# A change to a kernel

A Trainium2 kernel in Tile. Each change is traced through the code before it is run; then its result is given, and at the end why.

## The inputs

From the reference program:

~~~python
D_MODEL = 2048
BATCH = 1
SEQ = 256
DEPTH = 1
CHUNK = 64
NORM_EPS = 1e-6
GDN_HEADS = 8
GDN_HEAD_DIM = 128
GDN_WIDTH = GDN_HEADS * GDN_HEAD_DIM
GDN_CONV = 4
ATT_HEADS = 8
ATT_HEAD_DIM = 128
ATT_WIDTH = ATT_HEADS * ATT_HEAD_DIM
ATT_LEFT_CHUNKS = 8
BAND = (ATT_LEFT_CHUNKS + 1) * CHUNK
REL_MAX = 256
REL_SIZE = REL_MAX + CHUNK
D_FF = 5504
IN_SPLIT = (GDN_WIDTH, GDN_WIDTH, GDN_WIDTH, GDN_WIDTH, GDN_HEADS, GDN_HEADS,
            ATT_WIDTH, ATT_WIDTH, ATT_WIDTH, D_MODEL, D_MODEL)
IN_WIDTH = sum(IN_SPLIT)
kernel_name = "hybrid_gdn_chunkattn_macaron_block"
_drawn_inputs = setup_inputs
def setup_inputs(seed: int = 0) -> dict:
    key = jax.random.key(seed)
    ks = jax.random.split(key, 24)
    f32 = jnp.float32
    L = DEPTH
    nrm = lambda k, shape, fan_in: jax.random.normal(k, shape, f32) * (fan_in ** -0.5)
    gain = lambda k, shape: 1.0 + 0.02 * jax.random.normal(k, shape, f32)
    dt = jnp.exp(jax.random.uniform(ks[8], (L, GDN_HEADS), f32, math.log(1e-3), math.log(1e-1)))
    return {
        "x": jax.random.normal(ks[0], (BATCH, SEQ, D_MODEL), f32),
        "ffn1_norm": gain(ks[1], (L, D_MODEL)),
        "ffn1_w_gate": nrm(ks[2], (L, D_MODEL, D_FF), D_MODEL),
        "ffn1_w_up": nrm(ks[3], (L, D_MODEL, D_FF), D_MODEL),
        "ffn1_w_down": nrm(ks[4], (L, D_FF, D_MODEL), D_FF),
        "mix_norm": gain(ks[5], (L, D_MODEL)),
        "w_in": nrm(ks[6], (L, D_MODEL, IN_WIDTH), D_MODEL),
        "gdn_conv": nrm(ks[7], (L, GDN_CONV, 3 * GDN_WIDTH), GDN_CONV),
        "gdn_A_log": jnp.log(jax.random.uniform(ks[9], (L, GDN_HEADS), f32, 1.0, 16.0)),
        "gdn_dt_bias": dt + jnp.log(-jnp.expm1(-dt)),
        "gdn_out_norm": gain(ks[10], (L, GDN_HEAD_DIM)),
        "att_q_norm": gain(ks[11], (L, ATT_HEAD_DIM)),
        "att_k_norm": gain(ks[12], (L, ATT_HEAD_DIM)),
        "att_rel_bias": 0.1 * jax.random.normal(ks[13], (L, ATT_HEADS, REL_SIZE), f32),
        "w_branch_gdn": nrm(ks[14], (L, GDN_WIDTH, D_MODEL), GDN_WIDTH),
        "w_branch_att": nrm(ks[15], (L, ATT_WIDTH, D_MODEL), ATT_WIDTH),
        "w_out": nrm(ks[16], (L, D_MODEL, D_MODEL), D_MODEL),
        "ffn2_norm": gain(ks[17], (L, D_MODEL)),
        "ffn2_w_gate": nrm(ks[18], (L, D_MODEL, D_FF), D_MODEL),
        "ffn2_w_up": nrm(ks[19], (L, D_MODEL, D_FF), D_MODEL),
        "ffn2_w_down": nrm(ks[20], (L, D_FF, D_MODEL), D_FF),
    }
def setup_inputs(seed=0):
    import zlib
    import numpy as np
    out = dict(_drawn_inputs(seed))
    spreads = {}
    factors = {'ffn1_norm': 5.903,
     'mix_norm': 5.132,
     'gdn_out_norm': 8.0,
     'att_q_norm': 8.0,
     'att_k_norm': 8.0,
     'att_rel_bias': 29.238,
     'ffn2_norm': 22.304}
    for name, (base, spread) in spreads.items():
        noise = np.random.default_rng([zlib.crc32(name.encode()), seed]).standard_normal(out[name].shape)
        drawn = base * np.exp(spread * noise) if base else spread * noise
        out[name] = __import__('jax').numpy.asarray(drawn.astype(out[name].dtype))
    for name, factor in factors.items():
        out[name] = (out[name] * factor).astype(out[name].dtype)
    return out
~~~

## The kernel

This version passes the check below. Parts that the changes do not touch are left out, as marked.

~~~python
from collections import deque
from contextlib import ExitStack
from itertools import chain
import numpy as np
import concourse.bass as bass
import concourse.tile as tile
from concourse import mybir
from concourse._compat import with_exitstack
F32 = mybir.dt.float32
F32R = mybir.dt.float32r
AF = mybir.ActivationFunctionType
ALU = mybir.AluOpType
AX = mybir.AxisListType
P = 128
T = 256
D = 2048
KD = D // P
FF = 5504
KF = FF // P
H = 8
W = H * P
EPS = 1e-6
BIG = 1e30
NB = 22
FAST = (0, 2, 5)
CHUNKS = ((0, 4), (4, 8), (8, 11))
B32 = 32
ZG = (352, 352, 336)
@with_exitstack
def block_kernel(ctx: ExitStack, tc: tile.TileContext, a: dict, out: bass.AP):
    nc = tc.nc
    PS = bass.MemoryType.PSUM
    cp = ctx.enter_context(tc.tile_pool(name="const", bufs=1))
    hp = ctx.enter_context(tc.tile_pool(name="heap", bufs=NB))
    tp = ctx.enter_context(tc.tile_pool(name="tmp", bufs=2))
    sp = ctx.enter_context(tc.tile_pool(name="small", bufs=1))
    dp = ctx.enter_context(tc.tile_pool(name="dram", bufs=1, space=bass.MemoryType.DRAM))
    accp = ctx.enter_context(tc.tile_pool(name="acc", bufs=4, space=PS))
    corep = ctx.enter_context(tc.tile_pool(name="core", bufs=4, space=PS))
    def heap(shape, dt, name):
        return hp.tile(shape, dt, tag="h", name=name)
    def acc_bank(name):
        return accp.tile([P, 512], F32, tag="acc", name=name)
    def core_bank(name):
        return corep.tile([P, 512], F32, tag="core", name=name)
    def f32(ap):
        return ap.bitcast(F32)
    vec = cp.tile([P, a["vec"].shape[1]], F32, name="vec")
    nc.sync.dma_start(vec, a["vec"])
    warm = cp.tile([P, 1], F32, name="warm")
# ... lines 51 to 53 left out
    xd = [[dp.tile([P, 512], F32, name=f"xd{d}{t}") for t in range(2)] for d in range(4)]
    def load_x(k, n):
        nc.sync.dma_start(xT[k // 8][:, k % 8 : k % 8 + n, :], a["x"][:, k : k + n, :])
    cst = cp.tile([P, 6, P], F32, name="cst")
    ident, upper, lower, m_lo, m_up, ones = (cst[:, i, :] for i in range(6))
    hd = cp.tile([P, 2, H], F32, name="hd")
    vcol = lambda i: vec[:, i : i + 1]
    V_N = (0, KD, 2 * KD)
    V_CONV = 3 * KD
    V_QN, V_KN, V_ON = (V_CONV + 96 + i for i in range(3))
    def rsqrt(dst, v, n, nm):
        s = tp.tile([P, 32], F32, name=f"rs_s{nm}", tag="su", bufs=4)[:, :n]
        r = tp.tile([P, 32], F32, name=f"rs_r{nm}", tag="su", bufs=4)[:, :n]
        nc.scalar.activation(s, v, AF.Sqrt)
        nc.vector.reciprocal(r, s)
        nc.vector.tensor_mul(s, r, r)
        nc.vector.tensor_mul(s, s, v)
        nc.vector.tensor_scalar(s, s, -0.5, 1.5, op0=ALU.mult, op1=ALU.add)
        nc.vector.tensor_mul(dst, r, s)
    later = deque()
    def after(n, fn):
        later.append([n, fn])
    def tick():
        for job in later:
            job[0] -= 1
        while later and later[0][0] <= 0:
            later.popleft()[1]()
    def flush():
        while later:
            later.popleft()[1]()
    def split_to(hi, lo, src):
        nc.scalar.copy(hi, src)
        nc.vector.tensor_sub(lo, src, f32(hi))
    def turn(src, n, name):
        for c0 in range(0, n, 2):
            ps = core_bank(f"{name}_{c0}")
            m = min(2, n - c0)
            for c in range(m):
                for t in range(2):
                    nc.tensor.transpose(
                        ps[:, c * T + t * P : c * T + (t + 1) * P], src(t)[:, (c0 + c) * P : (c0 + c + 1) * P], ident
                    )
            yield c0, m, ps[:, : m * T].rearrange("p (c t) -> p c t", c=m)
    class Xr:
        def __init__(self, nm, wi, fast=()):
            self.nm, self.wi, self.fast = nm, wi, fast
            self.blk, self.half = {}, None
            self.acc = sp.tile([P, 2, 4], F32, name=f"ssq{nm}", tag="ssq", bufs=2)
            self.rn = sp.tile([P, 2], F32, name=f"rn{nm}", tag="rn", bufs=2)
        def place(self, j):
            if j in self.fast:
                self.blk[j] = heap([P, 2, 8, P], F32R, f"xf{self.nm}_{j}")
            elif self.half is None:
                self.half = heap([P, 2, 2, 4, P], F32R, f"xr{self.nm}_{j}")
                self.blk[j] = self.half[:, 0]
            else:
                self.blk[j], self.half = self.half[:, 1], None
            return self.blk[j]
        def w(self, j, i):
            return vcol(V_N[self.wi] + 2 * j + i)
        def plain(self, j, src):
            b = self.place(j)
            for i in range(2):
                hi, lo = (b[:, s, 2 * i : 2 * i + 2, :].rearrange("p t x -> p (t x)") for s in range(2))
                nc.scalar.activation(hi, src(i), AF.Copy, scale=self.w(j, i))
                nc.vector.scalar_tensor_tensor(lo, src(i), self.w(j, i), f32(hi), op0=ALU.mult, op1=ALU.subtract)
        def sums(self, a, s):
            nc.vector.tensor_add(s[:, 0], a[:, 1], a[:, 3])
            nc.vector.tensor_sub(s[:, 1], s[:, 0], a[:, 0])
            nc.vector.tensor_sub(s[:, 2], a[:, 0], a[:, 1])
            nc.vector.tensor_sub(s[:, 3], a[:, 2], s[:, 1])
        def scale(self, j, src, a):
            for i in range(2):
                nc.scalar.activation(
                    a[:, 2 * i : 2 * i + 2, :].rearrange("p t x -> p (t x)"), src(i), AF.Copy, scale=self.w(j, i)
                )
        def more(self, j, src, blocks=slice(4, 8)):
            a, s = (wide(f"x{x}{self.nm}{j}").rearrange("p (b x) -> p b x", x=P) for x in "as")
            self.scale(j, src, a)
            self.sums(a, s)
            for b, v in ((0, a), (4, s)):
                if b >= blocks.start:
                    split_to(self.blk[j][:, 0, b : b + 4], self.blk[j][:, 1, b : b + 4], v)
        def add(self, j, src):
            if j in self.fast:
                self.place(j)
                self.more(j, src, slice(0, 8))
            else:
                self.plain(j, src)
        def turn(self, g, xs):
            for c0, m, ps in turn(lambda t: xs[t], 4, f"xt{self.nm}{g}"):
                self.add(2 * g + c0 // 2, lambda i: ps[:, i, :])
        def square(self, g, xs):
            for t in range(2):
                sq = wide(f"sq{self.nm}_{g}{t}")
                nc.scalar.activation(sq, xs[t], AF.Square, accum_out=self.acc[:, t, g : g + 1])
        def finish(self):
            v = sp.tile([P, 2], F32, name=f"nv{self.nm}", tag="nv", bufs=2)
            nc.vector.reduce_sum(v, self.acc, axis=AX.X)
            nc.vector.tensor_scalar(v, v, 1.0 / D, EPS, op0=ALU.mult, op1=ALU.add)
            rsqrt(self.rn, v, 2, f"n{self.nm}")
        def sums_of(self, j, i):
            return [self.blk[j][:, s, i] for s in range(2)]
        def st(self, k, t):
            return self.sums_of(k // 2, 2 * (k % 2) + t)
    def quads(blk):
        return lambda k, t: [blk[k // 4][:, k % 4, s, t * P : (t + 1) * P] for s in range(2)]
    def t_pieces(src, c0, nt, k0, k1):
        for k in range(k0, k1, 2):
            e = min(k + 2, k1)
            yield src[c0 : c0 + nt, :, k * P : e * P].rearrange("c p x -> p c x"), nt, e - k
    def n_pieces(src, n, kt):
        per = 1024 // n
        for k in range(0, kt, per):
            e = min(k + per, kt)
            yield src[:, k * n : e * n], n, e - k
    FG = [(c, min(4, KF - c)) for c in range(0, KF, 4)]
    def fast_pairs(f, i):
        return () if f == "1" and i == 0 else FAST
    def plan():
        for f in "12":
            for a0, a1 in CHUNKS:
                for i in range(a0, a1):
                    c, m = FG[i]
                    for j, gu in enumerate(zip(*(t_pieces(a[w + f], c, m, 0, KD) for w in ("wg", "wu")))):
                        yield j in fast_pairs(f, i), gu
                for d in range(4):
                    yield from twos(t_pieces(a["wd" + f], 4 * d, 4, FG[a0][0], sum(FG[a1 - 1])))
            if f == "2":
                return
            yield from twos(mixing())
    def twos(pieces):
        for p in pieces:
            yield False, (p, next(pieces))
    def mixing():
        c0 = 0
        for n in ZG:
            yield from n_pieces(a["wv"][:, c0 * KD : (c0 + n) * KD], n, KD)
            c0 += n
        for g in range(4):
            yield from n_pieces(a["wa"][g], 512, KD)
        for c in range(0, 24, 4):
            yield from t_pieces(a["wc"], c, 4, 0, KD)
        for d in range(4):
            yield from t_pieces(a["wbr"], KD + 4 * d, 4, 0, H)
        for d in range(4):
            yield from t_pieces(a["wgt"], KD + 4 * d, 4, 0, KD)
        for g in (4, 5):
            yield from n_pieces(a["wa"][g], 512, KD)
        for d in range(4):
            yield from t_pieces(a["wgt"], 4 * d, 4, 0, KD)
        for d in range(4):
            yield from t_pieces(a["wbr"], 4 * d, 4, 0, H)
        for d in range(4):
            yield from t_pieces(a["wo"], 4 * d, 4, 0, KD)
    weights = enumerate(plan())
    loaded, ready = deque(), deque()
    PREP, LOAD = 5, 2
    def load():
        i, (fast, pieces) = next(weights, (None, (None, None)))
        if pieces is None:
            return
        raw = heap([P, 2, 1024], F32, f"raw{i}")
        for at, (src, n, kk) in enumerate(pieces):
            if len(src.shape) == 3:
                nc.sync.dma_start(raw[:, at, : n * kk * P].rearrange("p (c x) -> p c x", c=n), src)
            else:
                nc.sync.dma_start(raw[:, at, : n * kk], src)
        loaded.append((i, fast, pieces, raw))
    def begin():
        while len(loaded) < 1 + LOAD and len(loaded) < left[0]:
            load()
        left[0] -= 1
        i, fast, pieces, raw = loaded.popleft()
        if not fast:
            out = []
            ms = [n * kk * (P if len(src.shape) == 3 else 1) for src, n, kk in pieces]
            cuts = [(slice(0, 2), ms[0])] if ms[0] == ms[1] else [(slice(at, at + 1), m) for at, m in enumerate(ms)]
            hl = [heap([P, 2, 1024], F32R, f"w{x}{i}") for x in "hl"]
            todo = [tuple(w[:, at, :m] for w in (*hl, raw)) for at, m in cuts]
            for hi, _, src in todo:
                nc.scalar.copy(hi, src)
            for at, (src, n, kk) in enumerate(pieces):
                if len(src.shape) == 3:
                    n *= P
                    cols = [w[:, at, : ms[at]].rearrange("p (c k x) -> p c k x", k=kk, x=P) for w in hl]
                    cols = [[w[:, :, j, :] for j in range(kk)] for w in cols]
                else:
                    cols = [[w[:, at, j * n : (j + 1) * n] for j in range(kk)] for w in hl]
                out.append((1, (*cols, n)))
            begun.append((todo, out))
            return
        n = pieces[0][1] * P
        s = heap([P, 4, n], F32, f"s{i}")
        w1 = heap([P, 2, 2 * n], F32R, f"w{i}")
        w2 = heap([P, 2, n], F32R, f"v{i}")
        R = raw[:, :, : 2 * n].rearrange("p b (c k x) -> p b c k x", k=2, x=P)
        S = s.rearrange("p b (c x) -> p b c x", x=P)
        nc.vector.tensor_sub(S[:, 0:2], R[:, 1].rearrange("p c k x -> p k c x"), R[:, :, :, 0])
        nc.vector.tensor_add(S[:, 2], S[:, 1], R[:, 0, :, 0])
        nc.vector.tensor_sub(S[:, 3], R[:, 0, :, 1], S[:, 2])
        col = lambda w: w.rearrange("p (c x) -> p c x", x=P)
        parts = [(w1[:, 0], w1[:, 1], raw[:, 0, : 2 * n]), (col(w2[:, 0]), col(w2[:, 1]), R[:, 1, :, 1])]
        for hi, lo, src in parts:
            nc.scalar.copy(hi, src)
        sh, sl = (heap([P, 4, n], F32R, f"s{x}{i}") for x in "hl")
        nc.scalar.copy(sh, s)
        parts.append((sh, sl, s))
        k = w1.rearrange("p s (c k x) -> p s c k x", k=2, x=P)
        w11, w21 = ([k[:, s, :, b, :] for s in range(2)] for b in range(2))
        t1, t3, t2, t4 = ((sh[:, b], sl[:, b]) for b in range(4))
        w22 = (w2[:, 0], w2[:, 1])
        prods = ((1, 0, w11), (2, 2, w21), (6, 5, t2), (7, 6, t3), (4, 3, t4), (5, 4, t1), (3, 7, w22))
        begun.append((parts, [(4, prods)]))
    begun = deque()
    taken = [0]
    def prepare():
        if not begun or (taken[0] and left[0]):
            begin()
        if len(begun) == 1 and taken[0] and left[0]:
            begin()
        todo, out = begun.popleft()
        for hi, lo, src in todo:
            nc.vector.tensor_sub(lo, src, f32(hi))
        ready.extend(out)
    left = [sum(1 for _ in plan())]
    def take_weights():
        tick()
        while sum(c for c, _ in ready) <= min(PREP, taken[0]) and (left[0] or begun):
            prepare()
        taken[0] += 1
        return ready.popleft()[1]
    def run(gen):
        for _ in gen:
            pass
    def weave(core, fill):
        for n in core:
            for _ in range(n):
                next(fill, None)
    def product(dst, act, wt, start, stop):
        (ah, al), (wh, wl) = act, wt
        dst = dst[:, : int(np.prod(wh.shape[1:]))]
        if len(wh.shape) == 3:
            dst = dst.rearrange("p (c x) -> p c x", x=P)
        nc.tensor.matmul(dst, ah, wh, start=start, stop=False)
        nc.tensor.matmul(dst, ah, wl, start=False, stop=False)
        nc.tensor.matmul(dst, al, wh, start=False, stop=stop)
    def gemm(pss, kt, st, n):
        run(gemm_steps(pss, kt, st, n))
    def gemm_steps(pss, kt, st, n):
        k = 0
        while k < kt:
            wh, wl, m = take_weights()
            assert m == n, (m, n)
            for w in zip(wh, wl):
                for t in range(2):
                    product(pss[t], st(k, t), w, k == 0, k == kt - 1)
                k += 1
            if k < kt:
                yield
    def pair(name):
        return [acc_bank(f"{name}{t}") for t in range(2)]
    def wide(name, n=512):
        return tp.tile([P, 512], F32, name=name, tag="w", bufs=8)[:, :n]
    def gate_up(nm, f, i, xr, jobs, feed):
        c, m = FG[i]
        n, fast = m * P, fast_pairs(f, i)
        size = {b: len(fast) for b in range(1, 9)}
        for b in (2, 3, 4, 8):
            size[b] += 2 * (KD // 2 - len(fast))
        size[8] -= len(fast)
        done = dict.fromkeys(size, 0)
        banks = {}
        def add(b, act, wt):
            if b not in banks:
                banks[b] = (acc_bank if b < 5 else core_bank)(f"pf{nm}_{c}_{b}")[:, :n]
            done[b] += 1
            product(banks[b], act, wt, done[b] == 1, done[b] == size[b])
        ev = {}
        idle = 0
        for j in range(KD // 2):
            if j in fast:
                ps = take_weights()
                for at, (b, i7, w) in enumerate(ps):
                    add(b, xr.sums_of(j, i7), w)
                    if at == 3:
                        tick()
            else:
                for s in range(2):
                    wh, wl, _ = take_weights()
                    if feed and s == 0:
                        feed(j)
                    for k, w in enumerate(zip(wh, wl)):
                        for t in range(2):
                            add((2, 4, 3, 8)[2 * s + t], xr.st(2 * j + k, t), w)
                    idle += 1
                    if idle > 3 and jobs:
                        jobs.popleft()()
            if fast and j == fast[-1]:
                idle = 1
                g0, u0, g1, u1 = (wide(f"e{nm}_{c}_{x}", n) for x in range(4))
                nc.scalar.copy(g0, banks[1])
                nc.vector.tensor_add(u0, banks[6], g0)
                nc.vector.tensor_add(g1, banks[7], u0)
                nc.vector.tensor_add(u1, banks[5], g1)
                nc.vector.tensor_add(u0, banks[5], u0)
                ev = {2: g0, 3: u0, 4: g1, 8: u1}
        if i == 0:
            xr.finish()
        gs = [ev.get(b) if fast else wide(f"g{nm}_{c}{b}", n) for b in (2, 4)]
        us = [ev.get(b) if fast else wide(f"u{nm}_{c}{b}", n) for b in (3, 8)]
        src = dict(banks)
        if fast:
            for b in (2, 3, 4, 8):
                nc.vector.tensor_add(ev[b], banks[b], ev[b])
            src = ev
        for t in range(2):
            sc = xr.rn[:, t : t + 1]
            nc.scalar.activation(gs[t], src[(2, 4)[t]], AF.Silu, scale=sc)
        for t in range(2):
            sc = xr.rn[:, t : t + 1]
            nc.vector.scalar_tensor_tensor(us[t], src[(3, 8)[t]], sc, gs[t], op0=ALU.mult, op1=ALU.mult)
        return us
    def ffn(nm, xr, nxt, feed=None):
        f = "1" if feed else "2"
        jobs = deque()
        def hidden(hb, us, m, c0):
            for c, mm, ps in turn(lambda t: us[t][:, c0 * P :], min(2, m - c0), f"{hb.name}_{c0}"):
                dst = hb[:, c0 : c0 + mm]
                split_to(dst[:, :, 0, :], dst[:, :, 1, :], ps)
        for a0, a1 in CHUNKS:
            hid = []
            for i in range(a0, a1):
                m = FG[i][1]
                us = gate_up(nm, f, i, xr, jobs, feed if i == 0 else None)
                hb = heap([P, 4, 2, T], F32R, f"hid{nm}_{i}")
                hid.append(hb)
                for c0 in range(0, m, 2):
                    jobs.append(lambda hb=hb, us=us, m=m, c0=c0: hidden(hb, us, m, c0))
            n = 3
            while jobs:
                after(n, jobs.popleft())
                n += 1
            last = a1 == len(FG)
            for d in range(4):
                pd = pair(f"pd{nm}_{a0}{d}")
                xs = fetch(d, f"{nm}{a0}")
                gemm(pd, sum(FG[a1 - 1]) - FG[a0][0], quads(hid), 512)
                for t in range(2):
                    nc.vector.scalar_tensor_tensor(xs[t], pd[t], 0.5, xs[t], op0=ALU.mult, op1=ALU.add)
                if not last:
                    put(xs, d)
                elif nxt:
                    norm(nxt, d, xs)
                elif d < 3:
                    after(3, lambda d=d, xs=xs: store(d, xs))
                else:
                    store(d, xs)
    def fetch(d, nm):
        xs = [wide(f"x{nm}_{d}{t}") for t in range(2)]
        for t in range(2):
            nc.sync.dma_start(xs[t], xd[d][t])
        return xs
    def put(xs, d):
        for t in range(2):
            nc.sync.dma_start(xd[d][t], xs[t])
    def norm(nxt, d, xs):
        put(xs, d)
        nxt.square(d, xs)
        after(3, lambda: nxt.turn(d, xs))
    def store(d, xs):
        for c0, m, ps in turn(lambda t: xs[t], 4, f"yt{d}"):
            y = wide(f"y{d}{c0}").rearrange("p (c t) -> p c t", c=m)
            if c0:
                nc.vector.tensor_copy(y, ps)
            else:
                nc.scalar.copy(y, ps)
            nc.sync.dma_start(out[:, 4 * d + c0 : 4 * d + c0 + m, :], y)
    def attention_project(xr, ab):
        nat = {nm: heap([P, 2, H, P], F32, f"att_{nm}") for nm in "qkv"}
        flat = nat["v"].rearrange("p t h d -> p t (h d)")
        c0 = 0
        for g, n in enumerate(ZG):
            pss = pair(f"pav{g}")
            gemm(pss, KD, xr.st, n)
            if g == 0:
                xr.finish()
            m = min(n, W - c0)
            for t in range(2):
                sc = xr.rn[:, t : t + 1]
                nc.scalar.activation(flat[:, t, c0 : c0 + m], pss[t][:, :m], AF.Copy, scale=sc)
                if m < n:
                    nc.scalar.activation(
                        ab[:, :, t, :], pss[t][:, m:n].rearrange("p (i h) -> p i h", i=2), AF.Copy, scale=sc
                    )
            c0 += n
        for i, nm in enumerate("qk"):
            for g in range(2):
                pss = pair(f"pa{nm}{g}")
                gemm(pss, KD, xr.st, 512)
                for t in range(2):
                    nc.scalar.activation(
                        nat[nm][:, t, 4 * g : 4 * g + 4, :], pss[t].rearrange("p (h d) -> p h d", h=4),
                        AF.Copy, scale=xr.rn[:, t : t + 1],
                    )
        return nat
    def attention(nat, ob):
        bias = heap([P, 2, H, P], F32, "att_bias")
        nc.sync.dma_start(bias, a["bias"])
        nc.vector.memset(bias[0:64, 0, :, 64:128], -BIG)
        ss = sp.tile([P, 2, 2, H], F32, name="att_ss")
        for i, nm in enumerate("qk"):
            sqb = heap([P, 2, H, P], F32, f"asq{nm}")
            for t in range(2):
# ... lines 468 to 471 left out
        v = sp.tile([P, 2, 2, H], F32, name="att_v")
        nc.vector.tensor_scalar(v, ss, 1.0 / P, EPS, op0=ALU.mult, op1=ALU.add)
        r = sp.tile([P, 2, 2, H], F32, name="att_r")
        flat = lambda t: t.rearrange("p i t h -> p (i t h)")
        rsqrt(flat(r), flat(v), 32, "att")
        nc.vector.tensor_scalar_mul(r[:, 0], r[:, 0], P**-0.5)
        qk = sp.tile([P, 1], F32, name="att_qk")
        nc.vector.tensor_mul(qk, vcol(V_QN), vcol(V_KN))
        tr = {}
        yield 3
        for i, nm in enumerate("qk"):
            for t in range(2):
                nc.vector.tensor_mul(
# ... lines 485 to 504 left out
        def scores(i, t, h0):
# ... lines 506 to 515 left out
            mx = sp.tile([P, hn], F32, name=f"mx{i}", tag="mx", bufs=3)
            nc.vector.tensor_reduce(mx, s, axis=AX.X, op=ALU.max, negate=True)
            den = sp.tile([P, hn], F32, name=f"den{i}", tag="den", bufs=3)
# ... lines 519 to 521 left out
        def turn(i, t, h0):
            hn, den = 4 // (t + 1), dens[i]
            s = scr[:, i % 2].rearrange("p (h k) -> p h k", h=hn)
            nc.vector.reciprocal(den, den)
            for j in range(hn):
                nc.vector.tensor_scalar_mul(s[:, j, :], s[:, j, :], den[:, j : j + 1])
            pt = core_bank(f"apt{i}")
            for j in range(4):
                nc.tensor.transpose(pt[:, j * P : (j + 1) * P], scr[:, i % 2, j * P : (j + 1) * P], ident)
            nc.scalar.copy(scr[:, 2 + i % 2], pt)
        def values(i, t, h0):
            hn = 4 // (t + 1)
            pT = scr[:, 2 + i % 2].rearrange("p (h a k) -> p h a k", h=hn, k=P)
            po = core_bank(f"ao{i}")
            for j in range(hn):
                for b in range(t + 1):
                    nc.tensor.matmul(
                        po[:, j * P : (j + 1) * P], vn[:, b, h0 + j, :], pT[:, j, b, :], start=(b == 0), stop=(b == t)
                    )
            dst = ob[h0 // 4][:, h0 % 4 : h0 % 4 + hn, :, t * P : (t + 1) * P]
            split_to(dst[:, :, 0, :], dst[:, :, 1, :], po[:, 0 : hn * P].rearrange("p (h k) -> p h k", h=hn))
        n = len(groups)
        for i in range(n + 2):
            for lag, stage in enumerate((scores, turn, values)):
                if 0 <= i - lag < n:
                    stage(i - lag, *groups[i - lag])
            yield 3
    def gdn_project(xr, blk):
        def convolve(i, hh, s):
            b = blk["qkv"[i]]
            for c0, m, ps in turn(lambda t: s[t], 4, f"ct{i}{hh}"):
                for c in range(m):
                    h = 4 * hh + c0 + c
                    y = b[:, h, :]
                    cw = lambda j: vcol(V_CONV + 4 * (8 * i + h) + j)
                    nc.scalar.activation(y, ps[:, c, :], AF.Copy, scale=cw(3))
                    for j in range(1, 4):
                        nc.vector.scalar_tensor_tensor(
                            y[:, j:], ps[:, c, : T - j], cw(3 - j), y[:, j:], op0=ALU.mult, op1=ALU.add
                        )
            y = b[:, 4 * hh : 4 * hh + 4, :]
            nc.scalar.activation(y, y, AF.Silu)
        for i, nm in enumerate("qkv"):
            blk[nm] = heap([P, H, T], F32, f"gdn_{nm}")
            for hh in range(2):
                pss = pair(f"pc{i}{hh}")
                yield from gemm_steps(pss, KD, xr.st, 512)
                s = [wide(f"c{i}{hh}{t}") for t in range(2)]
                for t in range(2):
                    nc.scalar.activation(s[t], pss[t], AF.Copy, scale=xr.rn[:, t : t + 1])
                after(3, lambda i=i, hh=hh, s=s: convolve(i, hh, s))
                yield
    def small(nm):
        return sp.tile([P, 2, H], F32, name=f"gs_{nm}")
    def gdn_decay(ab, dec):
        u = small("u")
        for t in range(2):
            nc.vector.tensor_add(u[:, t], ab[:, 0, t], hd[:, 1])
        e, den, s1, s2, pl = (small(n) for n in ("e", "den", "s1", "s2", "pl"))
        nc.scalar.activation(e, u, AF.Abs)
        nc.scalar.activation(e, e, AF.Exp, scale=-1.0)
        nc.vector.tensor_scalar_add(den, e, 2.0)
        nc.vector.reciprocal(den, den)
        nc.vector.tensor_mul(s1, e, den)
        nc.vector.tensor_mul(s2, s1, s1)
        nc.vector.tensor_scalar(pl, s2, 2.0 / 17, 2.0 / 15, op0=ALU.mult, op1=ALU.add)
        for c in (13, 11, 9, 7, 5, 3, 1):
            nc.vector.tensor_mul(pl, pl, s2)
# ... lines 590 to 593 left out
        al = sp.tile([P, H], F32, name="gs_al")
        nc.scalar.activation(al, hd[:, 0], AF.Exp)
        g = small("g")
        for t in range(2):
            nc.vector.scalar_tensor_tensor(g[:, t], u[:, t], -1.0, al, op0=ALU.mult, op1=ALU.mult)
        beta = small("beta")
        nc.scalar.activation(beta, ab[:, 1], AF.Exp, scale=-1.0)
        nc.vector.tensor_scalar_add(beta, beta, 1.0)
        nc.vector.reciprocal(beta, beta)
        pG = core_bank("pG")
        for t in range(2):
            nc.tensor.matmul(pG[:, t * H : (t + 1) * H], upper, g[:, t], start=True, stop=True)
        nc.tensor.matmul(pG[:, 2 * H : 3 * H], lower, g[:, 0], start=True, stop=True)
        G = small("G")
        nc.vector.tensor_copy(G.rearrange("p t h -> p (t h)"), pG[:, 0 : 2 * H])
        eL = sp.tile([P, H], F32, name="gs_eL")
        nc.scalar.activation(eL, pG[:, 2 * H : 3 * H], AF.Exp)
        eG = small("eG")
        nc.scalar.activation(eG, G, AF.Exp)
        yield 2
        pT = core_bank("pGT")
        nc.tensor.transpose(pT[0:16, 0:P], G.rearrange("p t h -> p (t h)"), ident)
        GT = sp.tile([16, P], F32, name="gdn_GT")
        nc.vector.tensor_copy(GT, pT[0:16, 0:P])
        gd = dp.tile([16, P], F32, name="gdn_G")
        nc.sync.dma_start(gd, GT)
        dec.update(beta=beta, G=G, eG=eG, eL=eL, gd=gd)
    def gdn_core(blk, dec, res):
        QT, KT, VT = blk["q"], blk["k"], blk["v"]
        beta, G, eG, eL, gd = (dec[n] for n in ("beta", "G", "eG", "eL", "gd"))
        Gb = heap([P, 2, H, P], F32, "gdn_Gb")
        nc.sync.dma_start(Gb.rearrange("p t h j -> p (t h) j"), gd.partition_broadcast(P))
        yield 1
        ss = sp.tile([P, 2, 2, H], F32, name="gdn_ss")
        kd = sp.tile([P, H, P], F32, name="gdn_kd")
        sqb = heap([P, 4, 4, P], F32, "gdn_sq")
        for i, src in enumerate((KT, QT)):
            for t in range(2):
                for hh in range(2):
                    ps = core_bank(f"psq{i}{t}{hh}")
                    for j in range(4):
                        nc.tensor.transpose(ps[:, j * P : (j + 1) * P], src[:, 4 * hh + j, t * P : (t + 1) * P], ident)
                    if i == 0 and t == 0:
                        for j in range(4):
                            h = 4 * hh + j
                            nc.scalar.activation(kd[:, h], ps[:, j * P : (j + 1) * P], AF.Copy, scale=eL[:, h : h + 1])
                    sq = sqb[:, 2 * t + hh]
                    nc.scalar.activation(sq, ps.rearrange("p (h d) -> p h d", h=4), AF.Square)
                    nc.vector.reduce_sum(ss[:, i, t, 4 * hh : 4 * hh + 4], sq, axis=AX.X)
                    yield (t + hh) % 2
        qe = small("qe")
        nc.vector.tensor_scalar(qe, ss[:, 1], EPS, P * EPS, op0=ALU.add, op1=ALU.mult)
        kv = small("kv")
        nc.vector.tensor_scalar_add(kv, ss[:, 0], EPS)
# ... lines 648 to 650 left out
        nc.vector.tensor_mul(brk, beta, rk)
        nc.vector.scalar_tensor_tensor(nbr2, brk, -1.0, rk, op0=ALU.mult, op1=ALU.mult)
        nc.vector.tensor_mul(nbg, nbr2, eG)
        E1 = heap([P, 2, H, P], F32, "gdn_E1")
        E2 = heap([P, 2, H, P], F32, "gdn_E2")
        for t in range(2):
            for hh in range(2):
                for j in range(4):
                    h = 4 * hh + j
                    sl = Gb[:, t, h]
                    gc = G[:, t, h : h + 1]
                    nc.vector.scalar_tensor_tensor(E1[:, t, h], sl, gc, m_lo, op0=ALU.subtract, op1=ALU.max)
                    nc.vector.scalar_tensor_tensor(E2[:, t, h], sl, gc, m_up, op0=ALU.subtract, op1=ALU.min)
                yield 1
        for t in range(2):
            nc.scalar.activation(E1[:, t], E1[:, t], AF.Exp, scale=-1.0)
            nc.scalar.activation(E2[:, t], E2[:, t], AF.Exp)
        tk = lambda B, h, t: B[:, h, t * P : (t + 1) * P]
        grp = lambda ps: ps.rearrange("p (h d) -> p h d", h=4)
        units = lambda B: B.rearrange("p t h d -> p (t h) d")
        lw = heap([P, 2, B32 * B32], F32, "gdn_lw")
        ls = heap([P, 4, 512], F32, "gdn_ls")
        Xl = ls[:, 0].rearrange("p (c i) -> p c i", i=B32)
        nc.sync.dma_start(Xl, a["xid"])
        halves = lambda n: [(slice(b, b + n), slice(b + n, b + 2 * n)) for b in range(0, P, 2 * n)]
        strips = [slice(b, b + B32) for b in range(0, P, B32)]
        for t in range(2):
            for hh in range(2):
                ps = core_bank(f"pkk{t}{hh}")
                for j in range(4):
                    h = 4 * hh + j
                    nc.tensor.matmul(ps[:, j * P : (j + 1) * P], tk(KT, h, t), tk(KT, h, t), start=True, stop=True)
                for j in range(4):
                    h = 4 * hh + j
                    nc.vector.scalar_tensor_tensor(
                        E1[:, t, h], ps[:, j * P : (j + 1) * P], nbr2[:, t, h : h + 1], E1[:, t, h],
                        op0=ALU.mult, op1=ALU.mult,
                    )
                yield 1
        A = units(E1)
        Dp = lw[:, 0].rearrange("p (j a u) -> p j a u", a=2, u=2 * H)
        L = lw[:, 1].rearrange("p (j i) -> p j i", i=B32)
        for n, b in enumerate(strips):
            src = A[b, :, b].rearrange("p u j -> p j u").unsqueeze(2).to_broadcast([B32, B32, 2, 2 * H])
            if n % 2:
                nc.vector.tensor_copy(Dp[b], src)
            else:
                nc.scalar.copy(Dp[b], src)
        yield 3
        nc.vector.transpose(lw[:, 1], lw[:, 0])
# ... lines 701 to 709 left out
        Tt = heap([P, 2 * H, P], F32, "gdn_T")
        nc.gpsimd.memset(Tt, 0.0)
        tiles = (slice(0, H), slice(H, 2 * H))
        pk = {}
# ... lines 714 to 720 left out
        yield 1
        def block(b, us):
            return ls[b, 1].rearrange("p (c a u) -> p u a c", a=2, u=2 * H)[:, us]
        R = ls[:, 2].rearrange("p (u c) -> p u c", c=64)
        Q = ls[:, 3].rearrange("p (u c) -> p u c", c=64)
# ... lines 726 to 771 left out
        S = QT[:, :, 0:P]
# ... lines 773 to 827 left out
        res[:] = o, ro
    def z_project(xr, res):
        z = heap([P, 2, H, P], F32, "gdn_z")
        for g in range(2):
            pss = pair(f"pz{g}")
            yield from gemm_steps(pss, KD, xr.st, 512)
            for t in range(2):
                nc.scalar.activation(
                    z[:, t, 4 * g : 4 * g + 4, :], pss[t].rearrange("p (h d) -> p h d", h=4),
                    AF.Silu, scale=xr.rn[:, t : t + 1],
                )
            yield
        res.append(z)
# ... lines 841 to 860 left out
        xs = [wide(f"xs{k4}{t}") for t in range(2)]
# ... lines 862 to 877 left out
    xr1.plain(0, pair_of_x(0))
    def feed(s):
        if s < 7:
            xr1.plain(s + 1, pair_of_x(s + 1))
        if s < 6:
            load_x(2 * s + 4, 2)
        if s == 1:
            nc.sync.dma_start(cst, a["cst"])
        if s == 6:
            nc.sync.dma_start(hd, a["hd"].partition_broadcast(P))
        if s > 2 and s % 2:
            stand((s - 3) // 2)
        if s == 7:
            stand(3)
            for j in FAST:
                xr1.more(j, pair_of_x(j))
# ... lines 894 to 896 left out
    ab = sp.tile([P, 2, 2, H], F32, name="gdn_ab")
# ... lines 898 to 905 left out
    def branch_att():
        G1.extend(heap([P, D], F32, f"gate1{t}") for t in range(2))
        for d in range(4):
            pss = pair(f"pwb{d}")
            yield from gemm_steps(pss, H, quads(ob), 512)
            for t in range(2):
                nc.scalar.copy(G1[t][:, 512 * d : 512 * (d + 1)], pss[t])
            yield
# ... lines 914 to 935 left out
    def merged(d):
        mg.append(heap([P, 4, 2, T], F32R, f"mg{d}"))
        for c0, m, ps in turn(lambda t: G1[t][:, 512 * d : 512 * (d + 1)], 4, f"mt{d}"):
            dst = mg[d][:, c0 : c0 + m]
            split_to(dst[:, :, 0, :], dst[:, :, 1, :], ps)
# ... lines 941 to 948 left out
        after(2, lambda d=d: merged(d))
# ... lines 950 to 952 left out
        xs = fetch(d, "wo")
# ... lines 954 to 958 left out
_ORDER = ["x", "vec", "cst", "xid", "hd", "bias", "wg1", "wu1", "wd1", "wa", "wv", "wc", "wgt", "wbr", "wo", "wg2", "wu2", "wd2"]
def _tiles_t(w):
    k, c = w.shape
    return np.ascontiguousarray(
        w.reshape(k // P, P, c // P, P).transpose(2, 1, 0, 3).reshape(c // P, P, k)
    )
def _tiles_n(w, n):
    k, c = w.shape
    return np.ascontiguousarray(
        w.reshape(k // P, P, c // n, n).transpose(2, 1, 0, 3).reshape(c // n, P, (k // P) * n)
    )
# ... lines 970 to 984 left out
    one = {k: np.asarray(v)[0] for k, v in i.items()}
    cols = lambda v: v.reshape(-1, P).T
# ... lines 987 to 1011 left out
        m["wd" + n] = _tiles_t(one[f + "_w_down"])
    return m
def kernel(**inputs):
# ... lines 1015 to 1019 left out
    for name in _ORDER:
        args[name] = nc.dram_tensor(name, m[name].shape, mybir.dt.from_np(m[name].dtype), kind="ExternalInput").ap()
    out = nc.dram_tensor("y", (P, KD, T), F32, kind="ExternalOutput").ap()
# ... lines 1023 to 1028 left out
~~~

## The check

Each version is built for the chip and then run in the instruction-level simulator with its race detector on. The run must end, and the outputs must be finite and agree with the reference within bounds. A version can fail by a data race, a semaphore race, a deadlock, NaN or inf, wrong values, a read of memory that it has not written, or a refusal by the build. The simulator fills memory that was never written with NaN and refuses most reads of bytes that still belong to an earlier tile. Tile gives a tile its slot at its first write; tiles of one tag take their slots in the order in which the code first writes them, while other ready work may be reordered; a deadlock over slots is found when the kernel is built.

## Change 1, to the kernel above

~~~diff
--- before.py
+++ after.py
@@ -23,6 +23,7 @@
 BIG = 1e30
 NB = 22
 FAST = (0, 2, 5)
+DOWN = (2, 4, 6)
 CHUNKS = ((0, 4), (4, 8), (8, 11))
 B32 = 32
 ZG = (352, 352, 336)
@@ -94,12 +95,18 @@
                         ps[:, c * T + t * P : c * T + (t + 1) * P], src(t)[:, (c0 + c) * P : (c0 + c + 1) * P], ident
                     )
             yield c0, m, ps[:, : m * T].rearrange("p (c t) -> p c t", c=m)
+    def act_sums(a, s):
+        nc.vector.tensor_add(s[:, 0], a[:, 1], a[:, 3])
+        nc.vector.tensor_sub(s[:, 1], s[:, 0], a[:, 0])
+        nc.vector.tensor_sub(s[:, 2], a[:, 0], a[:, 1])
+        nc.vector.tensor_sub(s[:, 3], a[:, 2], s[:, 1])
     class Xr:
         def __init__(self, nm, wi, fast=()):
             self.nm, self.wi, self.fast = nm, wi, fast
             self.blk, self.half = {}, None
             self.acc = sp.tile([P, 2, 4], F32, name=f"ssq{nm}", tag="ssq", bufs=2)
             self.rn = sp.tile([P, 2], F32, name=f"rn{nm}", tag="rn", bufs=2)
+            self.half_rn = sp.tile([P, 2], F32, name=f"rh{nm}", tag="rh", bufs=2)
         def place(self, j):
             if j in self.fast:
                 self.blk[j] = heap([P, 2, 8, P], F32R, f"xf{self.nm}_{j}")
@@ -117,11 +124,6 @@
                 hi, lo = (b[:, s, 2 * i : 2 * i + 2, :].rearrange("p t x -> p (t x)") for s in range(2))
                 nc.scalar.activation(hi, src(i), AF.Copy, scale=self.w(j, i))
                 nc.vector.scalar_tensor_tensor(lo, src(i), self.w(j, i), f32(hi), op0=ALU.mult, op1=ALU.subtract)
-        def sums(self, a, s):
-            nc.vector.tensor_add(s[:, 0], a[:, 1], a[:, 3])
-            nc.vector.tensor_sub(s[:, 1], s[:, 0], a[:, 0])
-            nc.vector.tensor_sub(s[:, 2], a[:, 0], a[:, 1])
-            nc.vector.tensor_sub(s[:, 3], a[:, 2], s[:, 1])
         def scale(self, j, src, a):
             for i in range(2):
                 nc.scalar.activation(
@@ -130,7 +132,7 @@
         def more(self, j, src, blocks=slice(4, 8)):
             a, s = (wide(f"x{x}{self.nm}{j}").rearrange("p (b x) -> p b x", x=P) for x in "as")
             self.scale(j, src, a)
-            self.sums(a, s)
+            act_sums(a, s)
             for b, v in ((0, a), (4, s)):
                 if b >= blocks.start:
                     split_to(self.blk[j][:, 0, b : b + 4], self.blk[j][:, 1, b : b + 4], v)
@@ -170,6 +172,8 @@
     FG = [(c, min(4, KF - c)) for c in range(0, KF, 4)]
     def fast_pairs(f, i):
         return () if f == "1" and i == 0 else FAST
+    def down_pairs(a0, a1):
+        return DOWN if sum(FG[a1 - 1]) - FG[a0][0] == 16 else ()
     def plan():
         for f in "12":
             for a0, a1 in CHUNKS:
@@ -177,8 +181,15 @@
                     c, m = FG[i]
                     for j, gu in enumerate(zip(*(t_pieces(a[w + f], c, m, 0, KD) for w in ("wg", "wu")))):
                         yield j in fast_pairs(f, i), gu
-                for d in range(4):
-                    yield from twos(t_pieces(a["wd" + f], 4 * d, 4, FG[a0][0], sum(FG[a1 - 1])))
+                k0, k1 = FG[a0][0], sum(FG[a1 - 1])
+                cols = lambda d: t_pieces(a["wd" + f], 4 * d, 4, k0, k1)
+                if down_pairs(a0, a1):
+                    for d in (0, 2):
+                        for j, ab in enumerate(zip(cols(d), cols(d + 1))):
+                            yield j in down_pairs(a0, a1), ab
+                else:
+                    for d in range(4):
+                        yield from twos(cols(d))
             if f == "2":
                 return
             yield from twos(mixing())
@@ -315,9 +326,7 @@
         return [acc_bank(f"{name}{t}") for t in range(2)]
     def wide(name, n=512):
         return tp.tile([P, 512], F32, name=name, tag="w", bufs=8)[:, :n]
-    def gate_up(nm, f, i, xr, jobs, feed):
-        c, m = FG[i]
-        n, fast = m * P, fast_pairs(f, i)
+    def seven(nm, n, fast, act, jobs=(), feed=None):
         size = {b: len(fast) for b in range(1, 9)}
         for b in (2, 3, 4, 8):
             size[b] += 2 * (KD // 2 - len(fast))
@@ -326,7 +335,7 @@
         banks = {}
         def add(b, act, wt):
             if b not in banks:
-                banks[b] = (acc_bank if b < 5 else core_bank)(f"pf{nm}_{c}_{b}")[:, :n]
+                banks[b] = (acc_bank if b < 5 else core_bank)(f"p{nm}_{b}")[:, :n]
             done[b] += 1
             product(banks[b], act, wt, done[b] == 1, done[b] == size[b])
         ev = {}
@@ -335,7 +344,7 @@
             if j in fast:
                 ps = take_weights()
                 for at, (b, i7, w) in enumerate(ps):
-                    add(b, xr.sums_of(j, i7), w)
+                    add(b, act(j, i7), w)
                     if at == 3:
                         tick()
             else:
@@ -345,62 +354,83 @@
                         feed(j)
                     for k, w in enumerate(zip(wh, wl)):
                         for t in range(2):
-                            add((2, 4, 3, 8)[2 * s + t], xr.st(2 * j + k, t), w)
+                            add((2, 4, 3, 8)[2 * s + t], act(j, 2 * k + t), w)
                     idle += 1
                     if idle > 3 and jobs:
                         jobs.popleft()()
             if fast and j == fast[-1]:
                 idle = 1
-                g0, u0, g1, u1 = (wide(f"e{nm}_{c}_{x}", n) for x in range(4))
+                g0, u0, g1, u1 = (wide(f"e{nm}_{x}", n) for x in range(4))
                 nc.scalar.copy(g0, banks[1])
                 nc.vector.tensor_add(u0, banks[6], g0)
                 nc.vector.tensor_add(g1, banks[7], u0)
                 nc.vector.tensor_add(u1, banks[5], g1)
                 nc.vector.tensor_add(u0, banks[5], u0)
                 ev = {2: g0, 3: u0, 4: g1, 8: u1}
+        if not fast:
+            return banks
+        for b in (2, 3, 4, 8):
+            nc.vector.tensor_add(ev[b], banks[b], ev[b])
+        return ev
+    def gate_up(nm, f, i, xr, jobs, feed):
+        c, m = FG[i]
+        n, fast = m * P, fast_pairs(f, i)
+        src = seven(f"f{nm}_{c}", n, fast, xr.sums_of, jobs, feed)
         if i == 0:
             xr.finish()
-        gs = [ev.get(b) if fast else wide(f"g{nm}_{c}{b}", n) for b in (2, 4)]
-        us = [ev.get(b) if fast else wide(f"u{nm}_{c}{b}", n) for b in (3, 8)]
-        src = dict(banks)
-        if fast:
-            for b in (2, 3, 4, 8):
-                nc.vector.tensor_add(ev[b], banks[b], ev[b])
-            src = ev
-        for t in range(2):
-            sc = xr.rn[:, t : t + 1]
-            nc.scalar.activation(gs[t], src[(2, 4)[t]], AF.Silu, scale=sc)
-        for t in range(2):
-            sc = xr.rn[:, t : t + 1]
-            nc.vector.scalar_tensor_tensor(us[t], src[(3, 8)[t]], sc, gs[t], op0=ALU.mult, op1=ALU.mult)
+            nc.vector.tensor_scalar_mul(xr.half_rn, xr.rn, 0.5)
+        gs = [src[b] if fast else wide(f"g{nm}_{c}{b}", n) for b in (2, 4)]
+        us = [src[b] if fast else wide(f"u{nm}_{c}{b}", n) for b in (3, 8)]
+        for t in range(2):
+            nc.scalar.activation(gs[t], src[(2, 4)[t]], AF.Silu, scale=xr.rn[:, t : t + 1])
+        for t in range(2):
+            nc.vector.scalar_tensor_tensor(
+                us[t], src[(3, 8)[t]], xr.half_rn[:, t : t + 1], gs[t], op0=ALU.mult, op1=ALU.mult
+            )
         return us
     def ffn(nm, xr, nxt, feed=None):
         f = "1" if feed else "2"
         jobs = deque()
-        def hidden(hb, us, m, c0):
+        def hidden(hb, us, m, c0, more):
             for c, mm, ps in turn(lambda t: us[t][:, c0 * P :], min(2, m - c0), f"{hb.name}_{c0}"):
                 dst = hb[:, c0 : c0 + mm]
                 split_to(dst[:, :, 0, :], dst[:, :, 1, :], ps)
+                if more is not None:
+                    s = wide(f"s{hb.name}_{c0}").rearrange("p (b x) -> p b x", x=P)
+                    act_sums(ps.rearrange("p c (t x) -> p (c t) x", x=P), s)
+                    split_to(more[:, 0], more[:, 1], s)
         for a0, a1 in CHUNKS:
-            hid = []
+            hid, fast, sums, half = [], down_pairs(a0, a1), {}, None
             for i in range(a0, a1):
                 m = FG[i][1]
                 us = gate_up(nm, f, i, xr, jobs, feed if i == 0 else None)
                 hb = heap([P, 4, 2, T], F32R, f"hid{nm}_{i}")
                 hid.append(hb)
                 for c0 in range(0, m, 2):
-                    jobs.append(lambda hb=hb, us=us, m=m, c0=c0: hidden(hb, us, m, c0))
+                    j = 2 * (i - a0) + c0 // 2
+                    if j in fast:
+                        half = heap([P, 2, 2, 4, P], F32R, f"hs{nm}_{i}{j}") if half is None else half
+                        sums[j], half = (half[:, 0], half) if len(sums) % 2 == 0 else (half[:, 1], None)
+                    jobs.append(lambda hb=hb, us=us, m=m, c0=c0, s=sums.get(j): hidden(hb, us, m, c0, s))
             n = 3
             while jobs:
                 after(n, jobs.popleft())
                 n += 1
             last = a1 == len(FG)
+            act = quads(hid)
+            if fast:
+                block = lambda j, b: act(2 * j + b // 2, b % 2) if b < 4 else [sums[j][:, s, b - 4] for s in range(2)]
+                for d in (0, 2):
+                    ev = seven(f"d{nm}_{a0}{d}", 512, fast, block)
+                    for b, (dd, t) in {2: (0, 0), 3: (1, 0), 4: (0, 1), 8: (1, 1)}.items():
+                        nc.gpsimd.dma_start(xd[d + dd][t], ev[b], accum_op=ALU.add)
+                continue
             for d in range(4):
                 pd = pair(f"pd{nm}_{a0}{d}")
                 xs = fetch(d, f"{nm}{a0}")
-                gemm(pd, sum(FG[a1 - 1]) - FG[a0][0], quads(hid), 512)
+                gemm(pd, sum(FG[a1 - 1]) - FG[a0][0], act, 512)
                 for t in range(2):
-                    nc.vector.scalar_tensor_tensor(xs[t], pd[t], 0.5, xs[t], op0=ALU.mult, op1=ALU.add)
+                    nc.vector.tensor_add(xs[t], xs[t], pd[t])
                 if not last:
                     put(xs, d)
                 elif nxt:
~~~

### Trace

1. Hunks in order.
 - `DOWN = (2, 4, 6)`: a new constant.
 - `sums` leaves `Xr` and becomes `act_sums(a, s)`: four VectorE instructions, operands as before.
 - `half_rn`: a small tile, tag `rh`, `bufs=2`. `more` now calls `act_sums`.
 - `down_pairs` and `plan`: 16-tile chunks of `wd` are zipped as columns d and d+1.
 - `seven`: the pair loop taken out of `gate_up`, with PSUM tags `acc` and `core`, four banks each, and `wide` tiles `e…`.
 - `gate_up`: `us` is scaled by `half_rn`.
 - `hidden`: new argument `more`; `act_sums` on the transposed bank, a `wide` tile `s`, and a split into a heap tile `hs`.
 - `ffn`: the down product through `seven`, then `nc.gpsimd.dma_start(xd[d + dd][t], ev[b], accum_op=ALU.add)`; the other path becomes `tensor_add`.

2. Chunk shapes. KF = 43, so FG has ten groups of 4 and one of 3. Chunks (0,4) and (4,8) hold 16 k tiles each; chunk (8,11) holds 43 − 32 = 11, so `down_pairs` gives `()` there. Sixteen k tiles are eight pairs, which equals KD//2, the trip count inside `seven`. The counts agree.

3. Does the weight order match the consumption? For d = 0, `plan` yields eight entries, each holding d's piece and d+1's piece (n = 4, kk = 2). A plain entry puts two items in `ready`, one for s = 0 (column d) and one for s = 1 (column d+1). A fast entry puts one item. `seven` takes two at j = 0,1,3,5,7 and one at j = 2,4,6. These match, first trip to last.

4. Do start and stop flags close? With three fast pairs every size is 3. Banks 2, 3, 4, 8 gain 2·5 = 10, giving 13, and `size[8] -= len(fast)` leaves 10. `prods` names banks 1 to 7 once per fast pair and never 8. Plain pairs add two per bank: 10 each for 2, 4, 3, 8. So bank 2 gets 13, bank 8 gets 10, bank 1 gets 3. Each group stops on its last product, and each owns a whole 2 KiB bank (512 fp32).

5. Could the banks run out? Plain j = 0 opens 2, 4, 3 on `acc` and 8 on `core`; j = 2 opens 1 on `acc` and 6, 7, 5 on `core`. All eight are open until j = 6, where 1, 6, 7 and 5 are evacuated. The remaining `hidden` jobs come from `after(3)` and `after(4)`, so they fire at the third and fourth `take_weights`, both at j = 1, when only bank 8 is on `core`. They fit before j = 2.

6. Are the sums written before use? Group 3's jobs are pairs 6 and 7. Pair 6 runs at the third tick and writes `hb` and `more`; `sums[6]` is read at j = 6. Pairs 2 and 4 are jobs queued after groups 1 and 2 and run inside later `gate_up` calls. `half` is created at j = 2 (len 0, slot `[:, 0]`), finished at j = 4 (len 1, slot `[:, 1]`, then None), and created anew at j = 6. Every half is written before it is read.

7. `half_rn` is written by `tensor_scalar_mul(xr.half_rn, xr.rn, 0.5)` at i == 0, after `finish()`, and read below it in the same and later groups. The 0.5 moves from the residual to `us`, and `tensor_add` then takes the plain sum, so the arithmetic is unchanged.

8. The accumulating DMA. It is issued from GpSimd, SBUF to DRAM, fp32 to fp32. The Trainium skill's DMA page puts accumulate on SWDGE only and warns that another access to the same bytes must wait for the earlier semaphore. The `xd` tiles come from a Tile pool, so their accesses are tracked and later `fetch` calls are ordered after. Within one loop d + dd and t name distinct tiles. The first writer of `xd` in ffn 1 is in a part left out (`stand`), so it is not judged; the earlier `fetch` read the same tiles.

9. Heap pressure. `hs` is 2·2·4·128·4 = 8 KiB, equal to `raw`, so the slot size is unchanged. In the down phase xr holds 6 slots, `hid` 4 and `hs` 2, leaving 10 of 22. A fast entry needs at most 6 (raw, s, w1, w2, sh, sl). The second `hs` is first written at j = 1, and the weights in front of it serve pairs that need neither it nor group 3's `hb`. No cycle appears.

10. Operands of `act_sums` at its new call. `turn` yields `ps[:, : m * T]`, a view of `core_bank`, which is in PSUM. `hidden` calls `act_sums(ps.rearrange("p c (t x) -> p (c t) x", x=P), s)`. The view merges, since c steps 256 = 2·128, and block order 2c + t matches `Xr`. Is each operand legal in that memory?

11. First instruction: `nc.vector.tensor_add(s[:, 0], a[:, 1], a[:, 3])`. Both inputs are PSUM slices of one bank. The third, `tensor_sub(s[:, 2], a[:, 0], a[:, 1])`, also has two PSUM inputs. The second and fourth have one each. In `more`, `a` is a `wide` tile in SBUF, so the old caller never did this; `seven` likewise copies `banks[1]` to SBUF before adding `banks[6]`.

12. The Trainium skill's PSUM page allows a VectorE instruction at most one tensor input from PSUM; given two, the chip reads the second as zeros and reports no error. The exceptions it names do not cover `tensor_add`. If the instruction got through, s0 would be a1 and s2 would be a0, and the fast products of pairs 2, 4 and 6 would be wrong. No line moves `ps` to SBUF first.

13. Weighing. Steps 2 to 9 close. Step 11 is certain on every schedule: it breaks an operand rule of the hardware in chunk 0 of both ffns. The breach is visible from the instruction alone, so a refusal at the build is the likeliest first failure; if nothing refuses it, finite wrong values would follow. Forecast: the build refuses the two-PSUM-input VectorE instruction.

Verdict before the run: the build refuses it (chance of passing: 10 in 100).

### Result

The version was refused by the build.

~~~text
AssertionError: tensor_tensor: in0 and in1 cannot both be in PSUM; an instruction reads at most one non-scalar input from PSUM (copy one to SBUF first)
  line 360, in seven: jobs.popleft()()
  line 414, in <lambda>: jobs.append(lambda hb=hb, us=us, m=m, c0=c0, s=sums.get(j): hidden(hb, us, m, c0, s))
  line 400, in hidden: act_sums(ps.rearrange("p c (t x) -> p (c t) x", x=P), s)
  line 99, in act_sums: nc.vector.tensor_add(s[:, 0], a[:, 1], a[:, 3])
~~~

## Trying a fix

Step 11 found it: the refused `nc.vector.tensor_add(s[:, 0], a[:, 1], a[:, 3])` at line 99, reached from `hidden` at line 400, has both slices in PSUM. Two of the sums need an SBUF source, so the call in `hidden` can copy the transposed bank first; `more` already passes a `wide` tile.

~~~diff
--- before.py
+++ after.py
@@ -397,6 +397,7 @@
                 split_to(dst[:, :, 0, :], dst[:, :, 1, :], ps)
                 if more is not None:
-                    s = wide(f"s{hb.name}_{c0}").rearrange("p (b x) -> p b x", x=P)
-                    act_sums(ps.rearrange("p c (t x) -> p (c t) x", x=P), s)
+                    v, s = (wide(f"{x}{hb.name}_{c0}").rearrange("p (b x) -> p b x", x=P) for x in "vs")
+                    nc.scalar.copy(v, ps.rearrange("p c (t x) -> p (c t) x", x=P))
+                    act_sums(v, s)
                     split_to(more[:, 0], more[:, 1], s)
         for a0, a1 in CHUNKS:
~~~

Every `act_sums` call then reads SBUF only, in the same block order. The new `wide` tile makes four for two such jobs beside two live `us` tiles, six of eight, and the jobs come before the next `e` tiles in the code. The 22 heap slots gain no tile, though `hs` leaves them tight, and the first accumulating DMA into `xd` is now reached. Those two hidden risks weigh more than the copy; a pass is likely. Chance of passing: 80 in 100.

The patched version deadlocked.

~~~text
DeadlockException: Deadlock detected!
Tile hid1_1_881_0_0_1021 (needed by I-1022, InstMatmult from kernel.py::94) is waiting for a slot of tag 'core' of pool 'core' (bufs=4); all of that tag's slots are held by pf1_8_5_903, pf1_8_6_891, pf1_8_7_895, pf1_8_8_942.
If the tiles on a line above must be live at the same time, raise bufs= for their tag or give some of them another tag.
  line 1054, in kernel: with tile.TileContext(nc) as tc:
~~~

### A second try, on top of the first

The operand fault is gone; a deadlock it hid now shows. In the group with c = 8, banks 5, 6, 7 and 8 hold all four `core` slots. `idle` reaches 4 at pair 3, so a `hidden` job asks for a fifth. Its transpose waits for the evacuation after pair 5, which writes the `e` tiles of tag `w`. Before the change a job wrote no `w` tile, so that evacuation could overtake it. Now the job's `s`, from the change, and `v`, from the first try, come first in that tag and wait for the transpose: a cycle. A repair can keep these jobs behind the `e` tiles. Gating the pop on the last fast pair does so: `idle`, reset to 1, reaches 4 and 5 at pair 7, where both jobs run. A new tag would take SBUF not shown to be free.

~~~diff
--- before.py
+++ after.py
@@ -357,5 +357,5 @@
                             add((2, 4, 3, 8)[2 * s + t], act(j, 2 * k + t), w)
                     idle += 1
-                    if idle > 3 and jobs:
+                    if idle > 3 and jobs and (not fast or j > fast[-1]):
                         jobs.popleft()()
             if fast and j == fast[-1]:
~~~

At pair 7 only bank 8 holds `core`, so the transposes find slots. Tag `w` then has two old `us`, four `e`, and one `v` and `s`: exactly eight, and the second job reuses the pair the first releases. The heap is the tight count: before the first down product it fits 22 only once `raw`, `s` and the pair 7 weights are released, by work that can run ahead. That and the untested accumulating DMA hold the odds down. Chance of passing: 72 in 100.

The patched version passed the check.

The runs confirm both faults, and the pass shows that neither the heap slots nor the accumulating DMA fails the check; the patched version was not run on a chip. The two patches together cure both faults. "four for two such jobs" and "the second job reuses the pair" are false: one job of each two has `more`, so one `v` and one `s` arise. The gate also moves jobs that write neither from pairs 3 and 4 to pair 7, though they could not close the cycle. Holding back only jobs with `more` was not tried.

## Why change 1 failed

The Trainium skill's PSUM page lets a VectorE instruction take at most one tensor input from PSUM. The third instruction of `act_sums`, `tensor_sub(s[:, 2], a[:, 0], a[:, 1])`, has the same defect as the first but is not reached. In the kernel before the change, `sums` got only `a` made by `wide`, in SBUF.

The second fault rests on the rule that tiles of one tag get their slots in the order of their first writes in the code. A job run inside the pair loop must not put a `wide` tile that waits for a PSUM slot in front of the `wide` tiles whose writes free that slot.

On a chip. The build refuses this version, so no program exists and nothing reaches a chip.

The trace in hindsight. Steps 10 to 12 decided the refusal: the view traced back to `core_bank`, the two instructions with two PSUM inputs picked out of four, and the one-input limit applied. These three steps are true.

Step 8 leaves the first writer of `xd` to the unprinted `stand`, which is a guess at where it lies. Step 13 left open whether the build refuses or lets wrong values through; the message settles that. The refusal came while the code was still being traced, so it settled neither the accumulating DMA of step 8 nor the heap slots of step 9. The patched version's pass bears out, for the check, the DMA and the absence of a heap cycle. Step 9 counts the tiles of one fast entry only, and leaves out the weights that `begin` and `take_weights` hold ahead. In step 13 "chunk 0 of both ffns" is too narrow, since chunk (4,8) also has 16 k tiles and takes the same path.

Step 5 counts banks for the down product only; jobs popped inside `gate_up` were not counted, and there the second run deadlocked. The `wide` tile `s` of the change alone suffices for that cycle by the rule of first writes; the `v` of the first try only joins it. Thus "Steps 2 to 9 close" in step 13 claims too much, and by that rule finite wrong values would not have followed had the instruction got through.

To carry over. When a helper written for SBUF tiles is given a new caller, trace each argument back to its pool: a VectorE instruction with two tensor inputs may take only one from PSUM. When a job that can run inside another loop gains a tile, count the slots at every place where it can run, and check that the tile does not wait for a slot that a later tile of its own tag must free.
